# A change to a kernel

A Trainium2 kernel in Tile. Each change is traced through the code before it is run; then its result is given, and at the end why.

## The inputs

From the reference program:

~~~python
D_MODEL = 1024
BATCH = 1
SEQ = 1024
DEPTH = 1
D_PLE = 256
M_HEADS = 4
M_HEAD_DIM = 128
M_WIDTH = M_HEADS * M_HEAD_DIM
M_CONV = 5
M_CHUNK = 64
N_GATE = 4 * M_HEADS
A_HEADS = 8
A_KV_HEADS = 2
A_HEAD_DIM = 64
A_WIDTH = A_HEADS * A_HEAD_DIM
A_KV_WIDTH = A_KV_HEADS * A_HEAD_DIM
A_GROUP = A_HEADS // A_KV_HEADS
WINDOW = 128
A_BLOCK = 128
MIX_WIDTH = M_WIDTH + A_WIDTH
IN_WIDTH = 4 * M_WIDTH + N_GATE + A_WIDTH + 2 * A_KV_WIDTH
D_FF = ((-(-8 * D_MODEL // 3) + 255) // 256) * 256
ALPHA = (2 * DEPTH) ** 0.25
BETA = (8 * DEPTH) ** -0.25
LN_EPS = 1e-5
MH_EPS = 1e-6
kernel_name = "hybrid_mlstm_swa_deepnorm_encoder"
_first_inputs = setup_inputs
_narrow_inputs = setup_inputs
~~~

The reference program's inputs, by name, type and shape:

~~~text
x: float32 [1, 1024, 1024]
p: float32 [1, 1, 1024, 256]
w_in: float32 [1, 1024, 2832]
b_gate: float32 [1, 16]
conv_w: float32 [1, 5, 1024]
conv_b: float32 [1, 1024]
mlstm_norm_g: float32 [1, 512]
attn_sink: float32 [1, 8]
w_out: float32 [1, 1024, 1024]
ln1_g: float32 [1, 1024]
ln1_b: float32 [1, 1024]
w_ffn_in: float32 [1, 1024, 5632]
w_ffn_out: float32 [1, 2816, 1024]
ln2_g: float32 [1, 1024]
ln2_b: float32 [1, 1024]
w_ple_gate: float32 [1, 1024, 1024]
w_ple_proj: float32 [1, 256, 1024]
~~~

## The kernel

This version passes the check below. Parts that the changes do not touch are left out, as marked.

~~~python
from contextlib import ExitStack
import concourse.bass as bass
import concourse.tile as tile
from concourse import mybir
from concourse._compat import with_exitstack
F32 = mybir.dt.float32
F32R = mybir.dt.float32r
AF = mybir.ActivationFunctionType
ALU = mybir.AluOpType
AX = mybir.AxisListType
PSUM = bass.MemoryType.PSUM
DRAM = bass.MemoryType.DRAM
P = 128
D = 1024
S = 1024
KT = D // P
NT = S // P
MH = 4
AH = 8
FT = 22
ALPHA = 2.0 ** 0.25
LN_EPS = 1e-5
MH_EPS = 1e-6
BIG = 1e30
C0W = 272
RA = (1, 3, 1)
RM = 2.0
NPL = 2
@with_exitstack
def hybrid_layer(
    ctx: ExitStack,
    tc: tile.TileContext,
    xT, xn, pT, wc0, wqk, waq, wv, wo, wout, wffi, wffo, wpg, wpp,
    cols, bgate, sinkr, ln1g, ln1b, ln2g, ln2b, identd, nrd, maskd,
    out,
):
    nc = tc.nc
    pe, act, dve, pool = nc.tensor, nc.scalar, nc.vector, nc.gpsimd
    const = ctx.enter_context(tc.tile_pool(name="const", bufs=1))
    xp = ctx.enter_context(tc.tile_pool(name="xp", bufs=1))
    yp = ctx.enter_context(tc.tile_pool(name="yp", bufs=1))
    wp = ctx.enter_context(tc.tile_pool(name="wp", bufs=1))
    pj = ctx.enter_context(tc.tile_pool(name="pj", bufs=3, space=PSUM))
    dr = ctx.enter_context(tc.tile_pool(name="dr", bufs=1, space=DRAM))
    NX = 16
# ... lines 46 to 49 left out
    def section_sb(name):
        scope_s.close()
        cur["wk"] = scope_s.enter_context(tc.tile_pool(name="wk" + name, bufs=1, reuse_waits="tile"))
    def section_ps(name, psum):
        scope_p.close()
        cur["ps"] = scope_p.enter_context(tc.tile_pool(name="ps" + name, bufs=1, space=PSUM, reuse_waits="tile"))
        cur["psn"] = psum
    def section(name, psum):
        section_sb(name)
        section_ps(name, psum)
    def W(shape, dt, name, bufs=1, tag=None):
        return cur["wk"].tile(shape, dt, name=name, tag=tag or name, bufs=bufs)
    def X(shape, dt, name):
        return xp.tile(shape, dt, name=name, tag="X", bufs=NX)
    def Y(shape, dt, name):
        return yp.tile(shape, dt, name=name, tag="Y", bufs=8)
    def bank(name, tag):
        return cur["ps"].tile([P, 512], F32, name=name, tag=tag, bufs=cur["psn"][tag])
    def pjb(name):
        return pj.tile([P, 512], F32, name=name, tag="pj")
    def flat(t):
        return t.rearrange("p a b -> p (a b)")
    def split(dst_hi, dst_lo, src, eng_lo=None):
        act.copy(dst_hi, src)
        if eng_lo == "halves":
            for c in range(2):
                cs = slice(c * 512, c * 512 + 512)
                pool.tensor_tensor(dst_lo[:, cs], src[:, cs], dst_hi[:, cs].bitcast(F32), ALU.subtract)
            return
        (eng_lo or pool).tensor_tensor(dst_lo, src, dst_hi.bitcast(F32), ALU.subtract)
    def load_w(src, shape, name, eng_lo=None, raw=None):
        if raw is None:
            raw = wp.tile([P] + shape, F32, name="raw_" + name, tag="raw", bufs=2)
        nc.sync.dma_start(raw, src)
        hi = wp.tile([P] + shape, F32R, name="hi_" + name, tag="whi", bufs=4)
        lo = wp.tile([P] + shape, F32R, name="lo_" + name, tag="wlo", bufs=4)
        f = flat if len(shape) == 2 else (lambda t: t)
        split(f(hi), f(lo), f(raw), eng_lo)
        return hi, lo
    last = {}
    def mm3(o, ah, al, bh, bl, start, stop, goes_on=False):
        pe.matmul(o, ah, bh, start=start, stop=False, skip_group_check=goes_on)
        pe.matmul(o, ah, bl, start=False, stop=False, skip_group_check=goes_on)
        last["mm"] = pe.matmul(o, al, bh, start=False, stop=stop, skip_group_check=goes_on)
    fillers, running, done = [], [], set()
    def until(name):
        while name not in done:
            fill(1)
    def fill(n):
# ... lines 99 to 114 left out
    def fillr():
        owed[0] += RM
        fill(int(owed[0]))
        owed[0] -= int(owed[0])
    def drain(n=0):
        while len(fillers) + len(running) > n:
            fill(1)
    def filler(load, body):
        st = {}
        def once():
            if "w" not in st:
                st["w"] = load()
        return {"load": once, "body": lambda: body(st["w"])}
    def proj_T(src, name, evac):
        def body(w):
            wh, wl = w
            for hf in range(2):
                o = pjb("pj_" + name)
                for kt in range(KT):
                    kp, j = divmod(kt, 2)
                    mm3(o, wh[:, kt, :], wl[:, kt, :], xh[kp, hf][:, j, :], xl[kp, hf][:, j, :], kt == 0, kt == KT - 1)
                    yield 1
                evac(o, hf)
            done.add(name)
        return filler(lambda: load_w(src, [8, P], name), body)
    section("S", {"c": 5})
    one_c = const.tile([P, 1], F32, name="one_c")
# ... lines 142 to 144 left out
    c0_cuts = [(0, 2), (2, 5), (5, 8)]
    def load_x(kp, hf, eng_lo, halves=False):
        raw = W([P, 2, 512], F32, f"xraw{kp}{hf}", 11, "xraw")
        h = X([P, 2, 512], F32R, f"xh{kp}{hf}")
# ... lines 149 to 154 left out
        def half(j):
            nc.sync.dma_start(raw[:, j, :], xT[kp, hf][:, j, :])
            split(h[:, j, :], l[:, j, :], raw[:, j, :], eng_lo)
        return half
    def load_c0(i):
        a, b = c0_cuts[i]
        raw = W([P, b - a, C0W], F32, f"c0raw{i}", 11, "xraw")
# ... lines 162 to 164 left out
        hi = wp.tile([P, b - a, C0W], F32R, name="hi_c00", tag="whi", bufs=4)
        lo = wp.tile([P, b - a, C0W], F32R, name="lo_c00", tag="wlo", bufs=4)
        c0.append((hi, lo))
        def part(j):
            nc.sync.dma_start(raw[:, j, :], wc0[:, j, :])
            split(hi[:, j, :], lo[:, j, :], raw[:, j, :], dve)
        return part
    def c0_at(kt):
        for i, (a, b) in enumerate(c0_cuts):
            if a <= kt < b:
                return c0[i][0][:, kt - a, :], c0[i][1][:, kt - a, :]
    def xs(kt, t):
        hf, tt = divmod(t, 4)
        kp, j = divmod(kt, 2)
        s = slice(tt * P, (tt + 1) * P)
        return xh[kp, hf][:, j, s], xl[kp, hf][:, j, s]
    first = [load_c0(0)] + [load_x(0, hf, dve, True) for hf in range(2)]
    for j in range(2):
        for piece in first:
# ... lines 184 to 192 left out
    ident = const.tile([P, P], F32, name="ident")
    nc.sync.dma_start(ident, identd)
    bg = const.tile([P, 16], F32, name="bg")
    nc.sync.dma_start(bg, bgate.to_broadcast([P, 16]))
    colt = const.tile([P, 8, 8], F32, name="colt")
    nc.sync.dma_start(colt, cols)
    snk = const.tile([P, 4, 2], F32, name="snk")
    nc.sync.dma_start(snk.rearrange("p a b -> p (a b)"), sinkr.to_broadcast([P, 8]))
    mhalf = const.tile([P, 4], F32, name="mhalf")
    dve.memset(mhalf, -0.5)
    nsnk = const.tile([P, 4, 2], F32, name="nsnk")
# ... lines 204 to 206 left out
        def evac(o, hf):
            if hf == 0:
                q2[j] = [Y([P, S], F32R, f"q2_{j}_{i}") for i in range(2)]
                biasd[j] = W([P, 2, 384], F32, "bias", 1)
                for i in range(2):
                    dve.tensor_scalar(biasd[j][:, i, :], nr, float(2.0 ** -(j + 4 * i + 1)), None, ALU.mult)
            cs = slice(hf * 512, hf * 512 + 512)
            for i in range(2):
                src = o[i * 64:i * 64 + 64, :]
                act.activation(q2[j][i][0:64, cs], src, AF.Copy, scale=0.125)
                dve.scalar_tensor_tensor(q2[j][i][64:128, cs], src, 0.125, q2[j][i][0:64, cs].bitcast(F32), ALU.mult, ALU.subtract)
        return proj_T(waq[j], f"aq{j}", evac)
    qk = {}
    def qk_tile(ct):
        def evac(o, hf):
            if hf == 0:
                pre = qk["pre", ct] = prep.tile([P, S + 4], F32, name="pre", tag="pre")
# ... lines 224 to 238 left out
    for kt in range(KT):
# ... lines 240 to 246 left out
    prep = scope_c.enter_context(tc.tile_pool(name="prep", bufs=1, reuse_waits="tile"))
# ... lines 248 to 252 left out
    GI = W([P, 2, MH, NT], F32, "GI")
    GF = W([P, 2, MH, NT], F32, "GF")
# ... lines 255 to 265 left out
    for hf in range(2):
# ... lines 267 to 327 left out
    mc = gB[:G64, 280:284]
# ... lines 329 to 335 left out
    mwd = dr.tile([2, MH, NT, 2, P], F32, name="mwd")
# ... lines 337 to 347 left out
    gcol = const.tile([P, 4, 64], F32, name="gcol")
# ... lines 349 to 352 left out
    mixa = dr.tile([2, 2, 2, P, S], F32, name="mixa")
    vd = dr.tile([NT, P, 512], F32, name="vd")
    vu = []
    for kp in range(4):
        raw = wp.tile([P, 2, 512], F32, name=f"vraw{kp}", tag="raw", bufs=2)
# ... lines 358 to 360 left out
    def v_tile(t):
        def body(w):
            o = pjb("pn_v")
            for kt in range(KT):
                ah, al = xs(kt, t)
                kp, j = divmod(kt, 2)
                mm3(o, ah, al, vu[kp][0][:, j, :], vu[kp][1][:, j, :], kt == 0, kt == KT - 1)
                yield 1
            vo = W([P, 512], F32, "vo", 1)
            act.copy(vo, o)
            nc.sync.dma_start(vd[t], vo)
        return filler(lambda: None, body)
    ed, etd, opd = {}, {}, {}
    def span(n):
        k0, k1 = max(0, n - 1), min(NT, n + 2)
        return k0, k1, (k1 - k0) * P
    def scores(j, n):
        until(f"aq{j}")
        k0, k1, L = span(n)
# ... lines 380 to 400 left out
        k0, k1, L = span(n)
# ... lines 402 to 413 left out
        k0, k1, L = span(n)
# ... lines 415 to 447 left out
    def o_tile(h):
        def evac(o, hf):
            if hf == 0:
                sod[h] = Y([P, S], F32, f"so{h}")
            act.activation(sod[h][:, hf * 512:hf * 512 + 512], o, AF.Sigmoid)
        return proj_T(wo[h], f"o{h}", evac)
    hsd = {}
    def mlstm_head(h):
# ... lines 456 to 463 left out
        for hf in range(2):
# ... lines 465 to 497 left out
        for hf in range(2):
# ... lines 499 to 520 left out
            for cc in range(4):
# ... lines 522 to 524 left out
                for d in range(2):
                    no_c = c == (0, 7)[d]
                    o = nd[:, d * 129:d * 129 + 129]
                    pe.matmul(o, pw[d][:, cc, :], va, start=True, stop=no_c)
                    if not no_c:
                        pe.matmul(o, qw[d][:, cc, :], Cs[d][:, c, :], start=False, stop=True)
                ndv = nd[:, 0:258].rearrange("p (d e) -> p d e", e=129)
                den = W([P, 2, 2], F32, "den", 4)
                dve.tensor_copy(den[:, 0, :], ndv[:, :, 128])
                dve.scalar_tensor_tensor(den[:, 1, :], den[:, 0, :], -1.0, den[:, 0, :], ALU.mult, ALU.max)
                dve.tensor_tensor(den[:, 1, :], den[:, 1, :], cFL.rearrange("p (d x) -> p d x", d=2)[:, :, h * 8 + c], ALU.max)
                dve.reciprocal(den[:, 1, :], den[:, 1, :])
                act.activation(hs[:, cc, :], ndv[:, 0, 0:128], AF.Copy, scale=den[:, 1, 0:1])
                dve.scalar_tensor_tensor(hs[:, cc, :], ndv[:, 1, 0:128], den[:, 1, 1:2], hs[:, cc, :], ALU.mult, ALU.add)
                dve.bn_stats(bs[:, cc, :], hs[:, cc, :])
                dve.bn_aggr(mv[:, cc, :], bs[:, cc, :])
                fillr()
            rs = W([P, 4], F32, "rs", 2)
            dve.tensor_scalar(rs, mv[:, :, 1], MH_EPS, None, ALU.add)
            pool.tensor_tensor(rs, rs, mhalf, ALU.pow)
            for cc in range(4):
                dve.tensor_scalar(hs[:, cc, :], hs[:, cc, :], mv[:, cc, 0:1], rs[:, cc:cc + 1], ALU.subtract, ALU.mult)
            hsd[h, hf] = hs
    def gated(h):
        until(f"o{h}")
        so = sod[h]
        for hf in range(2):
            hs = hsd[h, hf]
            tr = bank("tr", "ma")
            for cc in range(4):
                pe.transpose(tr[:, cc * P:(cc + 1) * P], hs[:, cc, :], ident)
            ss = so[:, hf * 512:hf * 512 + 512]
            dve.scalar_tensor_tensor(ss, tr, colt[:, h, 6:7], ss, ALU.mult, ALU.mult)
            fillr()
    def finish(h, hf):
        hp, hj = divmod(h, 2)
        if hj == 0:
            mh[hp, hf] = X([P, 2, 512], F32R, f"mh{hp}{hf}")
            ml[hp, hf] = X([P, 2, 512], F32R, f"ml{hp}{hf}")
        split(mh[hp, hf][:, hj, :], ml[hp, hf][:, hj, :], sod[h][:, hf * 512:hf * 512 + 512], dve)
    ya = [None] * NT
    stat, x1h, x1l = {}, {}, {}
    def out_proj(t, nh, kps, u, first):
        hf, tt = divmod(t, 4)
        s = slice(tt * P, (tt + 1) * P)
        o = pjb("yo")
        for kp in kps:
            for j in range(2):
                mm3(o, mh[kp, hf][:, j, s], ml[kp, hf][:, j, s], u[nh, kp][0][:, j, :], u[nh, kp][1][:, j, :],
                    kp == kps[0] and j == 0, kp == kps[1] and j == 1)
                yield 1
        ys = ya[t][:, nh * 512:nh * 512 + 512]
        if first:
            dve.scalar_tensor_tensor(ys, ys, ALPHA, o, ALU.mult, ALU.add)
        else:
            dve.tensor_tensor(ys, ys, o, ALU.add)
            if nh == 0:
                stat[t] = W([P, 2, 6], F32, "st1", 8)
            dve.bn_stats(stat[t][:, nh, :], ys)
    def load_wout(kps, eng):
        return {(nh, kp): load_w(wout[nh, kp], [2, 512], f"wo{nh}{kp}", eng) for nh in range(2) for kp in kps}
    def out_att(u):
        for jp in range(2):
            for hf in range(2):
                mh[2 + jp, hf] = X([P, 2, 512], F32R, f"mh{2 + jp}{hf}")
                ml[2 + jp, hf] = X([P, 2, 512], F32R, f"ml{2 + jp}{hf}")
                for q, dst in enumerate((mh, ml)):
                    nc.sync.dma_start(dst[2 + jp, hf].bitcast(F32), mixa[q, jp, :, :, hf * 512:hf * 512 + 512].rearrange("j p s -> p j s"))
        for nh in range(2):
            for t in range(NT):
                if nh == 0:
                    ya[t] = Y([P, D], F32, f"y{t}")
                    nc.sync.dma_start(ya[t], xn[t])
                yield from out_proj(t, nh, (2, 3), u, True)
    fillers += [qk_tile(2), qk_tile(3), qk_tile(4), qk_tile(5), o_tile(0), qk_tile(6), qk_tile(7), o_tile(1), o_tile(2), o_tile(3),
                filler(lambda: load_wout((2, 3), pool), out_att)]
    for h in range(MH):
        mlstm_head(h)
# ... lines 603 to 605 left out
        for hf in range(2):
            finish(h, hf)
    gated(MH - 1)
    for hf in range(2):
        finish(MH - 1, hf)
    drain()
    scope_s.close()
    scope_c.close()
    section("F", {"xt": 2, "fo": 3})
    def F4(shape, dt, name):
        return W(shape, dt, name, 16, "F4")
    g1a = F4([P, D], F32, "g1a")
    nc.sync.dma_start(g1a, ln1g.to_broadcast([P, D]))
    b1a = F4([P, D], F32, "b1a")
    nc.sync.dma_start(b1a, ln1b.to_broadcast([P, D]))
    def ln1_norm(t):
        y = ya[t]
        mv = W([P, 2], F32, "mv1", 3)
        rs = W([P, 2], F32, "rs1", 3)
        dve.bn_aggr(mv, stat[t])
        dve.tensor_scalar(rs[:, 0:1], mv[:, 1:2], LN_EPS, None, ALU.add)
        pool.tensor_tensor(rs[:, 0:1], rs[:, 0:1], mhalf[:, 0:1], ALU.pow)
        dve.scalar_tensor_tensor(rs[:, 1:2], mv[:, 0:1], -1.0, rs[:, 0:1], ALU.mult, ALU.mult)
        for nh in range(2):
            ys = y[:, nh * 512:nh * 512 + 512]
            act.activation(ys, ys, AF.Identity, scale=rs[:, 0:1], bias=rs[:, 1:2])
            dve.tensor_tensor(ys, ys, g1a[:, nh * 512:nh * 512 + 512], ALU.mult)
            pool.tensor_tensor(ys, ys, b1a[:, nh * 512:nh * 512 + 512], ALU.add)
        nc.sync.dma_start(yd[t], y)
    def ln1_tr(t):
        hf, tt = divmod(t, 4)
        s = slice(tt * P, (tt + 1) * P)
        y = ya[t]
        if tt == 0:
            for kp in range(4):
                x1h[kp, hf] = (F4 if hf == 0 else X)([P, 2, 512], F32R, f"x1h{kp}{hf}")
                x1l[kp, hf] = (F4 if hf == 0 else X)([P, 2, 512], F32R, f"x1l{kp}{hf}")
        for q in range(2):
            tb = bank("x1t", "xt")
            for kk in range(4):
                kt = q * 4 + kk
                pe.transpose(tb[:, kk * P:(kk + 1) * P], y[:, kt * P:(kt + 1) * P], ident)
            for kk2 in range(2):
                kp = q * 2 + kk2
                tv = tb[:, kk2 * 256:kk2 * 256 + 256].rearrange("p (a b) -> p a b", b=P)
                act.copy(x1h[kp, hf][:, :, s], tv)
                dve.tensor_tensor(x1l[kp, hf][:, :, s], tv, x1h[kp, hf][:, :, s].bitcast(F32), ALU.subtract)
    yd = dr.tile([NT, P, D], F32, name="yd")
    u = load_wout((0, 1), dve)
    for t in range(4):
        list(out_proj(t, 0, (0, 1), u, False))
    for t in range(NT):
        list(out_proj(t, 1, (0, 1), u, False))
        if t < 4:
            list(out_proj(t + 4, 0, (0, 1), u, False))
        ln1_norm(t)
        if t >= 1:
            ln1_tr(t - 1)
    NPR = FT // 2
    HB = {1: 0, 2: 1, 7: 2, 6: 3, 5: 4, 4: 5, 3: 6}
    SB = {7: 0, 3: 1, 5: 2, 6: 3}
    hb = [dr.tile([7, P, 2, 512], F32, name=f"hb{q}") for q in range((NPR + 1) // 2)]
    sb = [dr.tile([4, P, 2, 512], F32, name=f"sb{q}") for q in range((NPR + 1) // 2)]
    hy = {}
    def hidden(i):
        r, k = divmod(i, 2)
        if k == 0:
            hy[r] = Y([P, 2, 512], F32, f"ya{r}"), Y([P, 2, 512], F32, f"yb{r}")
        return hy[r][0][:, k, :], hy[r][1][:, 1 - k, :]
    def to_dram(dst, m0, r, src):
        n = src.shape[1]
        nc.sync.dma_start(dst[r // 2][m0:m0 + n, :, r % 2, :].rearrange("m p c -> p m c"), src)
    def hidden_sums(r):
        ta, tb = hy[r]
        b00, b10, b11, b01 = ta[:, 0, :], ta[:, 1, :], tb[:, 0, :], tb[:, 1, :]
        tc_, td = Y([P, 2, 512], F32, f"yc{r}"), Y([P, 2, 512], F32, f"yd{r}")
        for dst, x, y_ in ((tc_[:, 0, :], b01, b11), (tc_[:, 1, :], b00, tc_[:, 0, :]),
                           (td[:, 0, :], b01, b00), (td[:, 1, :], b10, tc_[:, 1, :])):
            dve.tensor_tensor(dst, x, y_, ALU.subtract)
        to_dram(hb, 0, r, ta)
        to_dram(hb, 2, r, tc_)
        to_dram(hb, 4, r, td)
        to_dram(hb, 6, r, tb[:, 0:1, :])
    def weight_sums(r):
        a0, a1 = X([P, 2, 512], F32, f"sa{r}"), X([P, 2, 512], F32, f"sb{r}")
        nc.sync.dma_start(a0, wffo[r, 0])
        nc.sync.dma_start(a1, wffo[r, 1])
        x00, x01, x10, x11 = a0[:, 0, :], a0[:, 1, :], a1[:, 0, :], a1[:, 1, :]
        dve.tensor_tensor(x00, x10, x00, ALU.subtract)
        dve.tensor_tensor(x10, x10, x11, ALU.add)
        dve.tensor_tensor(x11, x00, x11, ALU.add)
        dve.tensor_tensor(x01, x01, x11, ALU.subtract)
        to_dram(sb, 0, r, a0)
        to_dram(sb, 2, r, a1)
    def blk(k, hf):
        return [(x1h[2 * k + q, hf], x1l[2 * k + q, hf]) for q in range(2)]
    def f32(t):
        return t.bitcast(F32)
    def ffn_plain(i, w, hf):
        b = []
        for q in range(2):
            o = pjb("fi")
            for kt in range(KT):
                kp, j = divmod(kt, 2)
                mm3(o, w[q][0][:, kt, :], w[q][1][:, kt, :], x1h[kp, hf][:, j, :], x1l[kp, hf][:, j, :], kt == 0, kt == KT - 1)
            b.append(o)
        g = hd[i][hf]
        act.activation(g, b[0], AF.Silu)
        dve.tensor_tensor(g, g, b[1], ALU.mult)
    def plain_w(i):
        return [load_w(wffi[i, q], [8, P], f"fi{i}{q}", "halves") for q in range(2)]
    def staging(shape, name, tag="raw", bufs=2):
        return wp.tile(shape, F32, name=name, tag=tag, bufs=bufs)
    def diff(new, plus, minus, name, engs, stage):
        r = []
        for q in range(2):
            h, l = new([P, 2, 512], F32R, f"{name}h{q}"), new([P, 2, 512], F32R, f"{name}l{q}")
            t = flat(stage([P, 2, 512], f"{name}s{q}"))
            eng = engs[q]
            eng.tensor_tensor(t, flat(f32(plus[q][0])), flat(f32(minus[q][0])), ALU.subtract)
            eng.tensor_tensor(t, t, flat(f32(plus[q][1])), ALU.add)
            eng.tensor_tensor(t, t, flat(f32(minus[q][1])), ALU.subtract)
            act.copy(flat(h), t)
            dve.tensor_tensor(flat(l), t, flat(f32(h)), ALU.subtract)
            r.append((h, l))
        return r
    def wino_w(i):
        rg = wp.tile([P, 8, P], F32, name=f"rg{i}", tag="raw", bufs=2)
        nc.sync.dma_start(rg, wffi[i, 0])
        ru = wp.tile([P, 8, P], F32, name=f"ru{i}", tag="raw", bufs=2)
        nc.sync.dma_start(ru, wffi[i, 1])
        def pair(k):
            return (wp.tile([P, 8, P], F32R, name=f"a{k}h{i}", tag="whi", bufs=4),
                    wp.tile([P, 8, P], F32R, name=f"a{k}l{i}", tag="wlo", bufs=4))
        lo, up = slice(0, 4), slice(4, 8)
        def tmp(name):
            return W([P, 4, P], F32, f"{name}{i}", 2, "tmp")
        def halves(pr, sl, src):
            split(pr[0][:, sl, :], pr[1][:, sl, :], src, dve)
        p1 = pair(1)
        split(flat(p1[0]), flat(p1[1]), flat(rg), dve)
        s3, s2 = tmp("s3"), tmp("s2")
        (dve if i == NPL else pool).tensor_tensor(s3, ru[:, lo, :], rg[:, lo, :], ALU.subtract)
        (dve if i == NPL else pool).tensor_tensor(s2, s3, ru[:, up, :], ALU.add)
        p4, p2, p3 = pair(4), pair(2), pair(3)
        halves(p4, lo, s3)
        s4 = tmp("s4")
        pool.tensor_tensor(s4, rg[:, up, :], s2, ALU.subtract)
        halves(p2, lo, s2)
        halves(p2, up, s4)
        s1 = tmp("s1")
        pool.tensor_tensor(s1, ru[:, lo, :], ru[:, up, :], ALU.add)
        halves(p3, up, s1)
        halves(p3, lo, ru[:, up, :])
        return (p1, 0), (p1, 4), (p2, 4), (p3, 0), (p3, 4), (p2, 0), (p4, 0)
    us = {}
    def ffn_wino(i, w):
        r, k = divmod(i, 2)
        ha, hb_ = hidden(i)
        if k == 0:
            us[r] = X([P, 2, 512], F32, f"us{r}")
        u = us[r][:, k, :]
        def prod(m, o, first):
            (pr, k0), bb = w[m - 1], bs[m - 1]
            for kt in range(4):
                q, j = divmod(kt, 2)
                mm3(o, pr[0][:, k0 + kt, :], pr[1][:, k0 + kt, :], bb[q][0][:, j, :], bb[q][1][:, j, :],
                    first and kt == 0, kt == 3, not first)
        oa, ob, oc = bank("ma", "w"), pjb("mb"), bank("mc", "w")
        od = pjb("md") if i == NPL else None
        prod(1, oa, True)
        act.copy(ha, oa)
        prod(2, ob, True)
        add(ha, ha, ob)
        act.activation(ha, ha, AF.Silu)
        if od is not None:
            prod(3, od, True)
            prod(5, oc, True)
            act.copy(u, oc)
        prod(6, oa, False)
        act.copy(hb_, oa)
        if od is None:
            prod(5, oc, True)
            act.copy(u, oc)
        prod(7, oa, False)
        add(u, u, oa)
        if od is None:
            prod(3, oc, False)
            add(hb_, hb_, oc)
        else:
            add(hb_, hb_, od)
            add(hb_, hb_, oc)
        act.activation(hb_, hb_, AF.Silu)
        dve.tensor_tensor(hb_, hb_, u, ALU.mult)
        prod(4, oa, False)
        dve.tensor_tensor(ha, ha, oa, ALU.mult)
    def add(dst, x, y_, eng=None):
        (eng or dve).tensor_tensor(dst, x, y_, ALU.add)
    w = [plain_w(i) for i in range(NPL)]
    ln1_tr(7)
    hd = [hidden(i) for i in range(NPL)]
    ffn_plain(0, w[0], 0)
    t1 = diff(X, blk(0, 1), blk(0, 0), "t1", (dve, dve), staging)
    t3 = diff(F4, blk(0, 1), blk(1, 1), "t3", (pool, pool), lambda sh, n: F4(sh, F32, n))
    t2 = diff(X, blk(1, 1), t1, "t2", (dve, dve), lambda sh, n: F4(sh, F32, n))
    t4 = diff(F4, blk(1, 0), t2, "t4", (dve, pool), lambda sh, n: X(sh, F32, n))
    ffn_plain(0, w[0], 1)
    for i in range(1, NPL):
        for hf in (1, 0):
            ffn_plain(i, w[i], hf)
    section_ps("G", {"w": 5})
    b11, b21, b22 = blk(0, 0), blk(1, 0), blk(1, 1)
    bs = [b11, b21, b22, t4, t1, t2, t3]
    hidden_sums(0)
    summed = 0
    for i in range(NPL, FT):
        ffn_wino(i, wino_w(i))
        if i % 2:
            hidden_sums(i // 2)
        while summed < min(NPR, (i - NPL + 1) * 2 // 3):
            weight_sums(summed)
            summed += 1
    ya = []
    for t in range(NT):
        ya.append(Y([P, D], F32, f"x1{t}"))
        nc.sync.dma_start(ya[t], yd[t])
    MORDER = (1, 2, 7, 6, 5, 3, 4)
    AOF = {1: (0, 0), 2: (0, 1), 7: (1, 0), 6: (1, 0), 5: (0, 0), 3: (0, 1), 4: (1, 1)}
    BOF = {1: (0, 0), 2: (1, 0), 7: (0, 1), 6: (0, 1), 5: (0, 0), 3: (1, 1), 4: (1, 0)}
    ASUM = {7: ((1, 0), (1, 0), (0, 0), ALU.subtract), 6: ((1, 0), (1, 0), (1, 1), ALU.add),
            5: ((0, 0), (0, 0), (1, 0), ALU.add), 3: ((0, 1), (0, 1), (1, 0), ALU.subtract)}
    BSUM = {7: ((0, 1), (0, 1), (1, 1), ALU.subtract), 6: ((0, 1), (0, 0), (0, 1), ALU.subtract),
            5: ((0, 0), (1, 1), (0, 1), ALU.subtract), 4: ((1, 0), (1, 0), (0, 1), ALU.subtract)}
    def block_sum(raws, what, u, eng):
        if what is not None:
            (dst, x, y_, op), (r, nj) = what, u
            eng.tensor_tensor(raws[dst][r][:, :nj, :], raws[x][r][:, :nj, :], raws[y_][r][:, :nj, :], op)
    def piece(new, raw, nj, name, eng):
        h, l = new(name)
        act.copy(h[:, :nj, :], raw[:, :nj, :])
        eng.tensor_tensor(l[:, :nj, :], raw[:, :nj, :], f32(h[:, :nj, :]), ALU.subtract)
        return h, l
    def wpair(name):
        return [wp.tile([P, 2, 512], F32R, name=f"{name}{c}", tag=f"w{c}", bufs=4) for c in ("hi", "lo")]
    def fpair(name):
        return [F4([P, 2, 512], F32R, f"{name}{c}") for c in ("hi", "lo")]
    def run(o, units, tts=range(4)):
        for ui, (a, b, nj) in enumerate(units):
            for j in range(nj):
                for tt in tts:
                    s = slice(tt * P, (tt + 1) * P)
                    mm3(o[tt], b[0][:, j, s], b[1][:, j, s], a[0][:, j, :], a[1][:, j, :],
                        ui == 0 and j == 0, ui == len(units) - 1 and j == nj - 1)
    def temps(new, name):
        ts = [new([P, 2, 512], F32, f"{name}{i}") for i in range(2)]
        return [ts[tt // 2][:, tt % 2, :] for tt in range(4)]
    def yv(nh, hf, tt):
        return ya[hf * 4 + tt][:, nh * 512:nh * 512 + 512]
    def load_h(new, src, name, eng):
        a, b = new(name)
        for j in range(2):
            raw = W([P, 512], F32, f"r_{name}{j}", 2, "tmp")
            nc.sync.dma_start(raw, src[:, j, :])
            split(a[:, j, :], b[:, j, :], raw, eng)
        return a, b
    def load_raw(new, src, name):
        t = new([P, 2, 512], F32, name)
        nc.sync.dma_start(t, src)
        return t
    def embed(g, nh, hf, tt):
        act.activation(g, g, AF.Sigmoid)
        o = pjb("plp")
        s = slice(tt * P, (tt + 1) * P)
        for j in range(2):
            mm3(o, pu[hf][0][:, j, s], pu[hf][1][:, j, s], wu[nh][0][:, j, :], wu[nh][1][:, j, :], j == 0, j == 1)
        dve.tensor_tensor(g, g, o, ALU.mult)
        ys = yv(nh, hf, tt)
        dve.scalar_tensor_tensor(ys, ys, ALPHA, g, ALU.mult, ALU.add)
    def tmpg(name):
        return W([P, 512], F32, name, 2, "tmp")
    rawg = {}
    for (nh, k), new in (((0, 0), X), ((0, 1), X), ((1, 0), staging), ((1, 1), F4)):
        rawg[nh, k] = [load_raw((lambda sh, dt, n: staging(sh, n)) if new is staging else new, wpg[nh, 2 * k + q], f"wpg{nh}{k}{q}")
                       for q in range(2)]
    pu, wu = {}, {}
    gs = {}
    for m in MORDER:
        for q in range(2):
            block_sum(rawg, ASUM.get(m), (q, 2), (dve, pool)[q])
        units = [(piece(wpair, rawg[AOF[m]][q], 2, f"g{m}{q}", (dve, pool)[q]), bs[m - 1][q], 2) for q in range(2)]
        o = [bank(f"pg{m}{tt}", "w") for tt in range(4)]
        run(o, units)
        if m == 1:
            gs["c"] = temps(F4, "pc")
        if m == 2:
            wu[0] = load_h(fpair, wpp[0], "wpp0", dve)
            pu[0] = load_h(fpair, pT[0], "p0", dve)
        if m == 7:
            gs["v"] = temps(F4, "pv")
            pu[1] = load_h(fpair, pT[1], "p1", pool)
            wu[1] = load_h(lambda n: [X([P, 2, 512], F32R, f"{n}{c}") for c in ("hi", "lo")], wpp[1], "wpp1", pool)
        cs, vs = gs["c"], gs.get("v")
        for tt in range(4):
            if m == 1:
                act.copy(cs[tt], o[tt])
            elif m == 2:
                e = tmpg("e2")
# ... lines 913 to 924 left out
            elif m == 3:
                add(cs[tt], cs[tt], o[tt])
                embed(cs[tt], 0, 1, tt)
            else:
                add(vs[tt], vs[tt], o[tt])
                embed(vs[tt], 1, 0, tt)
    g2b = staging([P, D], "g2b")
    nc.sync.dma_start(g2b, ln2g.to_broadcast([P, D]))
    b2b = staging([P, D], "b2b")
    nc.sync.dma_start(b2b, ln2b.to_broadcast([P, D]))
    AW = {1: (0, 0), 2: (0, 1), 4: (1, 1)}
    cnt = [0]
    def new_pair(name):
        cnt[0] += 1
        return (wpair if cnt[0] % 3 == 0 else fpair)(name)
    def unit(m, q):
        nj = min(2, NPR - 2 * q)
        xa = X([P, 2, 512], F32, f"fa{m}{q}")
        if m in AW:
            nh, k = AW[m]
            nc.sync.dma_start(xa[:, :nj, :], wffo[2 * q:2 * q + nj, nh, :, k, :].rearrange("r p c -> p r c"))
        else:
            nc.sync.dma_start(xa[:, :nj, :], sb[q][SB[m]][:, :nj, :])
        xb = X([P, 2, 512], F32, f"fb{m}{q}")
        nc.sync.dma_start(xb[:, :nj, :], hb[q][HB[m]][:, :nj, :])
        return piece(new_pair, xa, nj, f"wo{m}{q}", dve), piece(new_pair, xb, nj, f"ho{m}{q}", dve), nj
    def run_out(o, units, first, tts=range(4)):
        for ui, (a, b, nj) in enumerate(units):
            for j in range(nj):
                for tt in tts:
                    s = slice(tt * P, (tt + 1) * P)
                    mm3(o[tt], b[0][:, j, s], b[1][:, j, s], a[0][:, j, :], a[1][:, j, :],
                        first and ui == 0 and j == 0, ui == len(units) - 1 and j == nj - 1, not first)
    def ffn_out():
        for t in range(NT):
            stat[t] = W([P, 2, 6], F32, "st2", 8)
        oa = [bank(f"oa{tt}", "w") for tt in range(4)]
        ob = None
        dst = {1: (0, 0), 2: (0, 0), 6: (0, 1), 5: (1, 1), 7: (1, 1), 3: (0, 1), 4: (1, 0)}
        for m in (1, 2, 6, 5, 7, 3, 4):
            if m in (2, 5):
                ob = [pjb(f"ob{m}{tt}") if tt < 3 else bank(f"ob{m}{tt}", "w") for tt in range(4)]
            o = ob if m in (2, 5, 3) else oa
            units = [unit(m, q) for q in range((NPR + 1) // 2)]
            first = m in (1, 2, 5)
            if m != 4:
                run_out(o, units, first)
            nh, hf = dst[m]
            for tt in range(4):
                if m == 4:
                    run_out(o, units, first, [tt])
                y, t = yv(nh, hf, tt), hf * 4 + tt
                add(y, y, o[tt])
# ... lines 978 to 989 left out
        for nh in range(2):
# ... lines 991 to 1000 left out
    def a(n):
        return np.asarray(inp[n], dtype=np.float32)
# ... lines 1003 to 1014 left out
    def nat(w):
        return w.reshape(4, 2, P, -1, 512).transpose(3, 0, 2, 1, 4)
# ... lines 1017 to 1041 left out
_ORDER = ["xT", "xn", "pT", "wc0", "wqk", "waq", "wv", "wo", "wout", "wffi", "wffo", "wpg", "wpp",
          "cols", "bgate", "sinkr", "ln1g", "ln1b", "ln2g", "ln2b", "identd", "nrd", "maskd"]
def kernel(**inputs):
# ... lines 1045 to 1049 left out
    for name in _ORDER:
        arr = lay[name]
        arrays[f"in_{name}_dram"] = arr
        args.append(nc.dram_tensor(f"in_{name}_dram", arr.shape, F32, kind="ExternalInput").ap())
    args.append(nc.dram_tensor("out_0_dram", (S, D), F32, kind="ExternalOutput").ap())
# ... lines 1055 to 1059 left out
~~~

## The check

Each version is built for the chip and then run in the instruction-level simulator with its race detector on. The run must end, and the outputs must be finite and agree with the reference within bounds. A version can fail by a data race, a semaphore race, a deadlock, NaN or inf, wrong values, a read of memory that it has not written, or a refusal by the build. The simulator fills memory that was never written with NaN and refuses most reads of bytes that still belong to an earlier tile. Tile gives a tile its slot at its first write; tiles of one tag take their slots in the order in which the code first writes them, while other ready work may be reordered; a deadlock over slots is found when the kernel is built.

## Change 1, to the kernel above

~~~diff
--- before.py
+++ after.py
@@ -25,7 +25,6 @@
 C0W = 272
 RA = (1, 3, 1)
 RM = 2.0
-NPL = 2
 @with_exitstack
 def hybrid_layer(
     ctx: ExitStack,
@@ -591,7 +590,7 @@
                 for q, dst in enumerate((mh, ml)):
                     nc.sync.dma_start(dst[2 + jp, hf].bitcast(F32), mixa[q, jp, :, :, hf * 512:hf * 512 + 512].rearrange("j p s -> p j s"))
         for nh in range(2):
-            for t in range(NT):
+            for t in (4, 5, 6, 7, 0, 1, 2, 3):
                 if nh == 0:
                     ya[t] = Y([P, D], F32, f"y{t}")
                     nc.sync.dma_start(ya[t], xn[t])
@@ -611,7 +610,7 @@
     drain()
     scope_s.close()
     scope_c.close()
-    section("F", {"xt": 2, "fo": 3})
+    section("F", {"w": 5})
     def F4(shape, dt, name):
         return W(shape, dt, name, 16, "F4")
     g1a = F4([P, D], F32, "g1a")
@@ -632,24 +631,61 @@
             dve.tensor_tensor(ys, ys, g1a[:, nh * 512:nh * 512 + 512], ALU.mult)
             pool.tensor_tensor(ys, ys, b1a[:, nh * 512:nh * 512 + 512], ALU.add)
         nc.sync.dma_start(yd[t], y)
+    def new_block(news, name):
+        return [(new([P, 2, 512], F32R, f"{name}h{q}"), new([P, 2, 512], F32R, f"{name}l{q}")) for q, new in enumerate(news)]
+    def tr_block(src, blk, tt, late=False):
+        s = slice(tt * P, (tt + 1) * P)
+        tb = pjb("x1s") if late else bank("x1t", "w")
+        for kk in range(4):
+            pe.transpose(tb[:, kk * P:(kk + 1) * P], src[:, kk * P:(kk + 1) * P], ident)
+        for q in range(2):
+            tv = tb[:, q * 256:q * 256 + 256].rearrange("p (a b) -> p a b", b=P)
+            act.copy(blk[q][0][:, :, s], tv)
+            dve.tensor_tensor(blk[q][1][:, :, s], tv, blk[q][0][:, :, s].bitcast(F32), ALU.subtract)
+    bx = {}
+    lohi = slice(0, 512), slice(512, 1024)
     def ln1_tr(t):
         hf, tt = divmod(t, 4)
-        s = slice(tt * P, (tt + 1) * P)
-        y = ya[t]
+        if t == 0:
+            bx["b11"], bx["b21"] = new_block((F4, F4), "b11"), new_block((F4, F4), "b21")
+        if t == 4:
+            bx["b22"] = new_block((F4, F4), "b22")
+        if hf == 0:
+            tr_block(ya[t][:, lohi[0]], bx["b11"], tt)
+            tr_block(ya[t][:, lohi[1]], bx["b21"], tt)
+        else:
+            tr_block(ya[t][:, lohi[1]], bx["b22"], tt)
+    def t_sums(tt):
+        y1, y2 = ya[tt], ya[tt + 4]
+        eng = dve if tt == 3 else pool
         if tt == 0:
-            for kp in range(4):
-                x1h[kp, hf] = (F4 if hf == 0 else X)([P, 2, 512], F32R, f"x1h{kp}{hf}")
-                x1l[kp, hf] = (F4 if hf == 0 else X)([P, 2, 512], F32R, f"x1l{kp}{hf}")
-        for q in range(2):
-            tb = bank("x1t", "xt")
-            for kk in range(4):
-                kt = q * 4 + kk
-                pe.transpose(tb[:, kk * P:(kk + 1) * P], y[:, kt * P:(kt + 1) * P], ident)
-            for kk2 in range(2):
-                kp = q * 2 + kk2
-                tv = tb[:, kk2 * 256:kk2 * 256 + 256].rearrange("p (a b) -> p a b", b=P)
-                act.copy(x1h[kp, hf][:, :, s], tv)
-                dve.tensor_tensor(x1l[kp, hf][:, :, s], tv, x1h[kp, hf][:, :, s].bitcast(F32), ALU.subtract)
+            bx["t1"], bx["t3"] = new_block((X, X), "t1"), new_block((X, X), "t3")
+        eng.tensor_tensor(y2[:, lohi[1]], y2[:, lohi[0]], y2[:, lohi[1]], ALU.subtract)
+        eng.tensor_tensor(y2[:, lohi[0]], y2[:, lohi[0]], y1[:, lohi[0]], ALU.subtract)
+        pool.tensor_tensor(y1[:, lohi[0]], y1[:, lohi[0]], y2[:, lohi[1]], ALU.subtract)
+        pool.tensor_tensor(y1[:, lohi[1]], y1[:, lohi[1]], y1[:, lohi[0]], ALU.subtract)
+        tr_block(y2[:, lohi[0]], bx["t1"], tt, tt == 3)
+        tr_block(y2[:, lohi[1]], bx["t3"], tt, tt == 3)
+    def t_sums_late():
+        bx["t2"], bx["t4"] = new_block((X, X), "t2"), new_block((F4, X), "t4")
+        for tt in range(4):
+            tr_block(ya[tt][:, lohi[0]], bx["t2"], tt, True)
+        for tt in range(4):
+            tr_block(ya[tt][:, lohi[1]], bx["t4"], tt, True)
+    def wino_w1(i, new):
+        rg, ru = new(f"rg{i}"), new(f"ru{i}")
+        nc.sync.dma_start(rg, wffi[i, 0])
+        nc.sync.dma_start(ru, wffi[i, 1])
+        p1 = w_pair(i, 1)
+        split(flat(p1[0]), flat(p1[1]), flat(rg), dve)
+        return rg, ru, p1
+    def w_pair(i, k):
+        return (wp.tile([P, 8, P], F32R, name=f"a{k}h{i}", tag="whi", bufs=4),
+                wp.tile([P, 8, P], F32R, name=f"a{k}l{i}", tag="wlo", bufs=4))
+    def raw8(name):
+        return wp.tile([P, 8, P], F32, name=name, tag="raw", bufs=2)
+    def raw8f(name):
+        return F4([P, 8, P], F32, name)
     yd = dr.tile([NT, P, D], F32, name="yd")
     u = load_wout((0, 1), dve)
     for t in range(4):
@@ -661,6 +697,12 @@
         ln1_norm(t)
         if t >= 1:
             ln1_tr(t - 1)
+        if t >= 6:
+            t_sums(t - 6)
+        if t == 3:
+            ws = [wino_w1(0, raw8), wino_w1(1, raw8f)]
+    ln1_tr(7)
+    t_sums(2)
     NPR = FT // 2
     HB = {1: 0, 2: 1, 7: 2, 6: 3, 5: 4, 4: 5, 3: 6}
     SB = {7: 0, 3: 1, 5: 2, 6: 3}
@@ -687,7 +729,7 @@
         to_dram(hb, 4, r, td)
         to_dram(hb, 6, r, tb[:, 0:1, :])
     def weight_sums(r):
-        a0, a1 = X([P, 2, 512], F32, f"sa{r}"), X([P, 2, 512], F32, f"sb{r}")
+        a0, a1 = F4([P, 2, 512], F32, f"sa{r}"), F4([P, 2, 512], F32, f"sb{r}")
         nc.sync.dma_start(a0, wffo[r, 0])
         nc.sync.dma_start(a1, wffo[r, 1])
         x00, x01, x10, x11 = a0[:, 0, :], a0[:, 1, :], a1[:, 0, :], a1[:, 1, :]
@@ -697,57 +739,20 @@
         dve.tensor_tensor(x01, x01, x11, ALU.subtract)
         to_dram(sb, 0, r, a0)
         to_dram(sb, 2, r, a1)
-    def blk(k, hf):
-        return [(x1h[2 * k + q, hf], x1l[2 * k + q, hf]) for q in range(2)]
     def f32(t):
         return t.bitcast(F32)
-    def ffn_plain(i, w, hf):
-        b = []
-        for q in range(2):
-            o = pjb("fi")
-            for kt in range(KT):
-                kp, j = divmod(kt, 2)
-                mm3(o, w[q][0][:, kt, :], w[q][1][:, kt, :], x1h[kp, hf][:, j, :], x1l[kp, hf][:, j, :], kt == 0, kt == KT - 1)
-            b.append(o)
-        g = hd[i][hf]
-        act.activation(g, b[0], AF.Silu)
-        dve.tensor_tensor(g, g, b[1], ALU.mult)
-    def plain_w(i):
-        return [load_w(wffi[i, q], [8, P], f"fi{i}{q}", "halves") for q in range(2)]
     def staging(shape, name, tag="raw", bufs=2):
         return wp.tile(shape, F32, name=name, tag=tag, bufs=bufs)
-    def diff(new, plus, minus, name, engs, stage):
-        r = []
-        for q in range(2):
-            h, l = new([P, 2, 512], F32R, f"{name}h{q}"), new([P, 2, 512], F32R, f"{name}l{q}")
-            t = flat(stage([P, 2, 512], f"{name}s{q}"))
-            eng = engs[q]
-            eng.tensor_tensor(t, flat(f32(plus[q][0])), flat(f32(minus[q][0])), ALU.subtract)
-            eng.tensor_tensor(t, t, flat(f32(plus[q][1])), ALU.add)
-            eng.tensor_tensor(t, t, flat(f32(minus[q][1])), ALU.subtract)
-            act.copy(flat(h), t)
-            dve.tensor_tensor(flat(l), t, flat(f32(h)), ALU.subtract)
-            r.append((h, l))
-        return r
-    def wino_w(i):
-        rg = wp.tile([P, 8, P], F32, name=f"rg{i}", tag="raw", bufs=2)
-        nc.sync.dma_start(rg, wffi[i, 0])
-        ru = wp.tile([P, 8, P], F32, name=f"ru{i}", tag="raw", bufs=2)
-        nc.sync.dma_start(ru, wffi[i, 1])
-        def pair(k):
-            return (wp.tile([P, 8, P], F32R, name=f"a{k}h{i}", tag="whi", bufs=4),
-                    wp.tile([P, 8, P], F32R, name=f"a{k}l{i}", tag="wlo", bufs=4))
+    def wino_w2(i, rg, ru, p1):
         lo, up = slice(0, 4), slice(4, 8)
         def tmp(name):
             return W([P, 4, P], F32, f"{name}{i}", 2, "tmp")
         def halves(pr, sl, src):
             split(pr[0][:, sl, :], pr[1][:, sl, :], src, dve)
-        p1 = pair(1)
-        split(flat(p1[0]), flat(p1[1]), flat(rg), dve)
         s3, s2 = tmp("s3"), tmp("s2")
-        (dve if i == NPL else pool).tensor_tensor(s3, ru[:, lo, :], rg[:, lo, :], ALU.subtract)
-        (dve if i == NPL else pool).tensor_tensor(s2, s3, ru[:, up, :], ALU.add)
-        p4, p2, p3 = pair(4), pair(2), pair(3)
+        pool.tensor_tensor(s3, ru[:, lo, :], rg[:, lo, :], ALU.subtract)
+        pool.tensor_tensor(s2, s3, ru[:, up, :], ALU.add)
+        p4, p2, p3 = w_pair(i, 4), w_pair(i, 2), w_pair(i, 3)
         halves(p4, lo, s3)
         s4 = tmp("s4")
         pool.tensor_tensor(s4, rg[:, up, :], s2, ALU.subtract)
@@ -757,78 +762,78 @@
         pool.tensor_tensor(s1, ru[:, lo, :], ru[:, up, :], ALU.add)
         halves(p3, up, s1)
         halves(p3, lo, ru[:, up, :])
-        return (p1, 0), (p1, 4), (p2, 4), (p3, 0), (p3, 4), (p2, 0), (p4, 0)
+        return {3: (p2, 4), 4: (p3, 0), 5: (p3, 4), 6: (p2, 0), 7: (p4, 0)}
     us = {}
-    def ffn_wino(i, w):
+    def prod(w, m, o, first):
+        (pr, k0), bb = w[m], bs[m]
+        for kt in range(4):
+            q, j = divmod(kt, 2)
+            mm3(o, pr[0][:, k0 + kt, :], pr[1][:, k0 + kt, :], bb[q][0][:, j, :], bb[q][1][:, j, :],
+                first and kt == 0, kt == 3, not first)
+    def wino_a(i, p1):
         r, k = divmod(i, 2)
         ha, hb_ = hidden(i)
         if k == 0:
             us[r] = X([P, 2, 512], F32, f"us{r}")
-        u = us[r][:, k, :]
-        def prod(m, o, first):
-            (pr, k0), bb = w[m - 1], bs[m - 1]
-            for kt in range(4):
-                q, j = divmod(kt, 2)
-                mm3(o, pr[0][:, k0 + kt, :], pr[1][:, k0 + kt, :], bb[q][0][:, j, :], bb[q][1][:, j, :],
-                    first and kt == 0, kt == 3, not first)
-        oa, ob, oc = bank("ma", "w"), pjb("mb"), bank("mc", "w")
-        od = pjb("md") if i == NPL else None
-        prod(1, oa, True)
+        w = {1: (p1, 0), 2: (p1, 4)}
+        oa, ob = bank("ma", "w"), pjb("mb")
+        prod(w, 1, oa, True)
         act.copy(ha, oa)
-        prod(2, ob, True)
+        prod(w, 2, ob, True)
         add(ha, ha, ob)
         act.activation(ha, ha, AF.Silu)
-        if od is not None:
-            prod(3, od, True)
-            prod(5, oc, True)
+        return ha, hb_, us[r][:, k, :], oa
+    def wino_b(i, w, ha, hb_, u, oa):
+        oc = bank("mc", "w")
+        if i == 0:
+            od = pjb("md")
+            prod(w, 3, od, True)
+            act.copy(hb_, od)
+            prod(w, 5, oc, True)
             act.copy(u, oc)
-        prod(6, oa, False)
-        act.copy(hb_, oa)
-        if od is None:
-            prod(5, oc, True)
+            add(hb_, hb_, oc)
+            t_sums_late()
+            bs[6], bs[4] = bx["t2"], bx["t4"]
+            prod(w, 6, oa, False)
+            add(hb_, hb_, oa)
+            prod(w, 7, oa, False)
+            add(u, u, oa)
+        else:
+            prod(w, 6, oa, False)
+            act.copy(hb_, oa)
+            prod(w, 5, oc, True)
             act.copy(u, oc)
-        prod(7, oa, False)
-        add(u, u, oa)
-        if od is None:
-            prod(3, oc, False)
-            add(hb_, hb_, oc)
-        else:
-            add(hb_, hb_, od)
+            prod(w, 7, oa, False)
+            add(u, u, oa)
+            prod(w, 3, oc, False)
             add(hb_, hb_, oc)
         act.activation(hb_, hb_, AF.Silu)
         dve.tensor_tensor(hb_, hb_, u, ALU.mult)
-        prod(4, oa, False)
+        prod(w, 4, oa, False)
         dve.tensor_tensor(ha, ha, oa, ALU.mult)
     def add(dst, x, y_, eng=None):
         (eng or dve).tensor_tensor(dst, x, y_, ALU.add)
-    w = [plain_w(i) for i in range(NPL)]
-    ln1_tr(7)
-    hd = [hidden(i) for i in range(NPL)]
-    ffn_plain(0, w[0], 0)
-    t1 = diff(X, blk(0, 1), blk(0, 0), "t1", (dve, dve), staging)
-    t3 = diff(F4, blk(0, 1), blk(1, 1), "t3", (pool, pool), lambda sh, n: F4(sh, F32, n))
-    t2 = diff(X, blk(1, 1), t1, "t2", (dve, dve), lambda sh, n: F4(sh, F32, n))
-    t4 = diff(F4, blk(1, 0), t2, "t4", (dve, pool), lambda sh, n: X(sh, F32, n))
-    ffn_plain(0, w[0], 1)
-    for i in range(1, NPL):
-        for hf in (1, 0):
-            ffn_plain(i, w[i], hf)
-    section_ps("G", {"w": 5})
-    b11, b21, b22 = blk(0, 0), blk(1, 0), blk(1, 1)
-    bs = [b11, b21, b22, t4, t1, t2, t3]
-    hidden_sums(0)
+    bs = {1: bx["b11"], 2: bx["b21"], 3: bx["b22"], 5: bx["t1"], 7: bx["t3"]}
+    w2 = {0: wino_w2(0, *ws[0])}
+    early = [wino_a(0, ws[0][2])]
+    t_sums(3)
+    early.append(wino_a(1, ws[1][2]))
     summed = 0
-    for i in range(NPL, FT):
-        ffn_wino(i, wino_w(i))
+    for i in range(FT):
+        if i > 1:
+            ws.append(wino_w1(i, raw8))
+            early.append(wino_a(i, ws[i][2]))
+        wino_b(i, w2[0] if i == 0 else wino_w2(i, *ws[i]), *early[i])
         if i % 2:
             hidden_sums(i // 2)
-        while summed < min(NPR, (i - NPL + 1) * 2 // 3):
+        while summed < min(NPR, (i - 1) * 2 // 3):
             weight_sums(summed)
             summed += 1
-    ya = []
-    for t in range(NT):
-        ya.append(Y([P, D], F32, f"x1{t}"))
-        nc.sync.dma_start(ya[t], yd[t])
+    ya = [None] * NT
+    def reload(ts, new):
+        for t in ts:
+            ya[t] = new([P, D], F32, f"x1{t}")
+            nc.sync.dma_start(ya[t], yd[t])
     MORDER = (1, 2, 7, 6, 5, 3, 4)
     AOF = {1: (0, 0), 2: (0, 1), 7: (1, 0), 6: (1, 0), 5: (0, 0), 3: (0, 1), 4: (1, 1)}
     BOF = {1: (0, 0), 2: (1, 0), 7: (0, 1), 6: (0, 1), 5: (0, 0), 3: (1, 1), 4: (1, 0)}
@@ -883,27 +888,38 @@
         dve.scalar_tensor_tensor(ys, ys, ALPHA, g, ALU.mult, ALU.add)
     def tmpg(name):
         return W([P, 512], F32, name, 2, "tmp")
+    def ypair(name):
+        return [Y([P, 2, 512], F32R, f"{name}{c}") for c in ("hi", "lo")]
+    def xpair(name):
+        return [X([P, 2, 512], F32R, f"{name}{c}") for c in ("hi", "lo")]
     rawg = {}
-    for (nh, k), new in (((0, 0), X), ((0, 1), X), ((1, 0), staging), ((1, 1), F4)):
-        rawg[nh, k] = [load_raw((lambda sh, dt, n: staging(sh, n)) if new is staging else new, wpg[nh, 2 * k + q], f"wpg{nh}{k}{q}")
-                       for q in range(2)]
+    def load_gate(nh, k, new):
+        rawg[nh, k] = [load_raw(new, wpg[nh, 2 * k + q], f"wpg{nh}{k}{q}") for q in range(2)]
+    load_gate(0, 0, F4)
+    load_gate(0, 1, lambda shape, dt, name: staging(shape, name))
+    load_gate(1, 0, X)
     pu, wu = {}, {}
     gs = {}
     for m in MORDER:
+        if m == 2:
+            load_gate(1, 1, F4)
+            wu[0] = load_h(ypair, wpp[0], "wpp0", dve)
+            pu[0] = load_h(ypair, pT[0], "p0", dve)
+            reload(range(4), Y)
+        if m == 6:
+            reload(range(4, 8), X)
+        if m == 5:
+            pu[1] = load_h(xpair, pT[1], "p1", pool)
+            wu[1] = load_h(xpair, wpp[1], "wpp1", pool)
         for q in range(2):
             block_sum(rawg, ASUM.get(m), (q, 2), (dve, pool)[q])
-        units = [(piece(wpair, rawg[AOF[m]][q], 2, f"g{m}{q}", (dve, pool)[q]), bs[m - 1][q], 2) for q in range(2)]
+        units = [(piece(wpair, rawg[AOF[m]][q], 2, f"g{m}{q}", (dve, pool)[q]), bs[m][q], 2) for q in range(2)]
         o = [bank(f"pg{m}{tt}", "w") for tt in range(4)]
         run(o, units)
         if m == 1:
             gs["c"] = temps(F4, "pc")
-        if m == 2:
-            wu[0] = load_h(fpair, wpp[0], "wpp0", dve)
-            pu[0] = load_h(fpair, pT[0], "p0", dve)
         if m == 7:
             gs["v"] = temps(F4, "pv")
-            pu[1] = load_h(fpair, pT[1], "p1", pool)
-            wu[1] = load_h(lambda n: [X([P, 2, 512], F32R, f"{n}{c}") for c in ("hi", "lo")], wpp[1], "wpp1", pool)
         cs, vs = gs["c"], gs.get("v")
         for tt in range(4):
             if m == 1:
~~~

### Trace

**Step 1. The diff in order.**
- `NPL` is removed.
- `out_att` visits tokens 4..7, then 0..3; this touches Y order only.
- Section F's PSUM becomes `{"w": 5}`.
- New `new_block`, `tr_block`, `ln1_tr`, `t_sums`, `t_sums_late` touch F4, X, pj and w.
- New `wino_w1`, `w_pair`, `raw8`, `raw8f` touch raw, F4, whi and wlo.
- The norm loop gains `t_sums(0)`, `t_sums(1)` and `ws` at t == 3; `ln1_tr(7)` and `t_sums(2)` follow after the loop.
- `weight_sums` moves from X to F4.
- The plain FFN and `diff` go; `wino_w2`, `wino_a`, `wino_b` replace them; `bs` becomes a dict.
- `ya` is reloaded by `reload`, half in Y and half in X; gate loads and `pu`/`wu` change pools.

**Step 2. Names.** Is `NPL`, `hd`, `blk` or the `fo` tag still used? The printed uses are all deleted. The old code replaced `fo` with `{"w": 5}` before the gate phase. `w_pair` is defined before the loop that calls `wino_w1`, and `add` before the first `wino_a`. `bs[m]` now has keys 1..7 without an offset, and both readers (`prod`, the gate loop) use `m` directly.

**Step 3. PSUM.** pj has 3 banks and w has 5, total 8. `bank("x1t", "w")` and the late `pjb("x1s")` are both [P, 512] F32, one bank each. The transposes take F32 input and F32 `ident`.

**Step 4. Algebra of the sums.** The old terms were t1 = b12−b11, t3 = b12−b22, t2 = b22−t1, t4 = b21−t2. In `t_sums`, y2 high = y2lo−y2hi = b12−b22 = t3. Then y2 low = b12−b11 = t1. Then y1 low = b11−t3 = b22−t1 = t2, and y1 high = b21−t2 = t4. The mapping 5:t1, 7:t3, 6:t2, 4:t4 matches the old list `[b11, b21, b22, t4, t1, t2, t3]` at m−1.

**Step 5. Are `ya` tiles overwritten while still needed?**
- t = 6: `t_sums(0)` changes ya[0] and ya[4]. Their `ln1_tr` ran at t = 1 and t = 5, and `yd[t]` was sent in `ln1_norm`; Tile orders the overwrite behind these reads.
- t = 7: ya[1] and ya[5]; `ln1_tr(5)` ran at t = 6.
- After the loop: ya[2] and ya[6], transposed at t = 3 and t = 7.
- `t_sums(3)` follows `ln1_tr(7)`.

All projections of each tile are done by its norm. The pool operations touch SBUF only.

**Step 6. Products.** For i = 0: hb = P3+P5, then plus (P1+P6); u = P5+(P1+P6+P7). Otherwise hb = P1+P6, u = P5+P1+P6+P7, and then hb gains P5+P3. These are the old sums. `oa` ends as P1+P6+P7+P4 for `ha`. `oa` stays in its own bank, so another bank's start flag does not clear it: the Trainium skill, PSUM page, confines the clear to the bank written. `t_sums_late` sets `bs[6]` and `bs[4]` before `prod(w, 6, ...)`. `bs[5]` is complete because `t_sums(3)` precedes `wino_b(0)`. Blocks 0 and 1 now use the weight layout already used for blocks 2..21.

**Step 7. whi and wlo, four slots each.** `u` takes four in order (0,0), (0,1), (1,0), (1,1). At t = 3, `out_proj(7, 0)` ends the use of u[0,*], so p1(0) and p1(1) fit. After t = 7, u[1,*] frees two for p4(0) and p2(0). p3(0) is a fifth tile, and its first write in `wino_w2(0)` is traced before `wino_a(0)`, the last reader of p1(0). Is that a cycle? Products 1 and 2 need p1(0), b11, b21, a w bank and a pj bank; none needs p3. p3 is read only by products 4 and 5. The tmp tiles held by p3's splits are not wanted by `wino_a`. The blocked writes can stand aside while ready matmuls go ahead, so the slot frees. For i = 1, p4(1) comes after `wino_b(0)`, and later trips hold p1, p4, p2, p3.

**Step 8. raw.** rg0 and ru0 fill the two slots from t = 3 until `wino_w2(0)`; nothing else asks for raw between. i = 1 uses F4, and i = 2 asks after both are released.

**Step 9. F4, 16 slots.** g1a and b1a make 2, b11 and b21 make 10, rg1 and ru1 make 12, b22 makes 16. t4's first pair needs 2: g1a and b1a are free after norm 7. `weight_sums(0)` first comes at i = 3 (4//3 = 1), using the slots of rg1 and ru1. At i = 18, 34//3 = 11, so all sums are made by the last trip. Gate: 14 lasting plus gate(0,0) is 16. After m = 1, b11 frees 4: cs takes 2 and gate(1,1) 2. After m = 2, b21 frees 4 and vs takes 2.

**Step 10. X, 16 slots.** At t = 6, t1 and t3 need 8. The eight attention tiles are dead, and the hf = 0 mlstm tiles too. If a slot still belongs to an hf = 1 tile, its reader `out_proj(7, 1)` does not need t1. Then us0, t2 (4) and t4's second pair (2) give 15, and us1 gives 16; each later us follows an earlier release. Gate: 14 plus gate(1,0) is 16. At m = 6 the reload of ya[4..7] needs 4, which t3 freed at m = 7. At m = 5, pu[1] and wu[1] need 4, which t2 freed at m = 6. In `ffn_out`, twelve slots remain for transient `xa`, `xb`.

**Step 11. Y, 8 slots.** The order is ya[4], 5, 6, 7, 0, 1, 2, 3. hy[0] needs two, before `t_sums_late`; ya[4] and ya[5] are released by `t_sums(0)` and `t_sums(1)`. yc0 and yd0 take the next two, hy[1] the slots of ya[0] and ya[1] after the late transposes. The gate phase uses 4 for pu[0], wu[0] and 4 for ya[0..3].

**Step 12. First use of reloaded data.** Printed uses: m = 3 embeds (0, 1) and m = 4 embeds (1, 0), both after all loads. The m = 2 load precedes its evacuation. The branches for m = 7, 6 and part of m = 2 and 5 are left out, as is the end of `ffn_out`; no fault is charged to them. The X tile [P, D] has the same 4096 bytes per partition as [P, 2, 512].

**Step 13. Forecast.** No step leaves an unordered access, an unwritten operand or a wrong term. The riskiest new access is p3(0)'s first write over p1(0)'s slot. It closes because `prod(w, 1, oa, True)` and `prod(w, 2, ob, True)` depend on nothing behind p3. The remaining doubt lies in slot scheduling and in the unprinted gate branches. The version is expected to pass.

Verdict before the run: it passes the check (chance of passing: 84 in 100).

### Result

The version passed the check.

## Why change 1 passed

A near version deadlocked:

~~~text
DeadlockException: Deadlock detected!
Tile g2b_8787 (needed by I-8788, InstDMACopy from kernel.py::936) is waiting for a slot of tag 'raw' of pool 'wp' (bufs=2); all of that tag's slots are held by wpg100_8103, wpg101_8105.
Tile wpg010_8099 (needed by I-8100, InstDMACopy from kernel.py::877) is waiting for a slot of tag 'X' of pool 'xp' (bufs=16); all of that tag's slots are held by t1h0_4768, t1h1_4770, t1l0_4769, t1l1_4771, t2h0_5036, t2h1_5038, t2l0_5037, t2l1_5039, t3h0_4772, t3h1_4774, t3l0_4773, t3l1_4775, t4h1_5042, t4l1_5043, wpg000_8095, wpg001_8097.
[cut]
~~~

From that version to this one (the hunks that bear on the fault; 3 others are left out):

~~~diff
--- before.py
+++ after.py
@@ -830,8 +830,9 @@
             weight_sums(summed)
             summed += 1
-    ya = []
-    for t in range(NT):
-        ya.append(Y([P, D], F32, f"x1{t}"))
-        nc.sync.dma_start(ya[t], yd[t])
+    ya = [None] * NT
+    def reload(ts, new):
+        for t in ts:
+            ya[t] = new([P, D], F32, f"x1{t}")
+            nc.sync.dma_start(ya[t], yd[t])
     MORDER = (1, 2, 7, 6, 5, 3, 4)
     AOF = {1: (0, 0), 2: (0, 1), 7: (1, 0), 6: (1, 0), 5: (0, 0), 3: (0, 1), 4: (1, 1)}
@@ -888,11 +889,27 @@
     def tmpg(name):
         return W([P, 512], F32, name, 2, "tmp")
+    def ypair(name):
+        return [Y([P, 2, 512], F32R, f"{name}{c}") for c in ("hi", "lo")]
+    def xpair(name):
+        return [X([P, 2, 512], F32R, f"{name}{c}") for c in ("hi", "lo")]
     rawg = {}
-    for (nh, k), new in (((0, 0), X), ((0, 1), X), ((1, 0), staging), ((1, 1), F4)):
-        rawg[nh, k] = [load_raw((lambda sh, dt, n: staging(sh, n)) if new is staging else new, wpg[nh, 2 * k + q], f"wpg{nh}{k}{q}")
-                       for q in range(2)]
+    def load_gate(nh, k, new):
+        rawg[nh, k] = [load_raw(new, wpg[nh, 2 * k + q], f"wpg{nh}{k}{q}") for q in range(2)]
+    load_gate(0, 0, F4)
+    load_gate(0, 1, lambda shape, dt, name: staging(shape, name))
+    load_gate(1, 0, X)
     pu, wu = {}, {}
     gs = {}
     for m in MORDER:
+        if m == 2:
+            load_gate(1, 1, F4)
+            wu[0] = load_h(ypair, wpp[0], "wpp0", dve)
+            pu[0] = load_h(ypair, pT[0], "p0", dve)
+            reload(range(4), Y)
+        if m == 6:
+            reload(range(4, 8), X)
+        if m == 5:
+            pu[1] = load_h(xpair, pT[1], "p1", pool)
+            wu[1] = load_h(xpair, wpp[1], "wpp1", pool)
         for q in range(2):
             block_sum(rawg, ASUM.get(m), (q, 2), (dve, pool)[q])
@@ -902,11 +919,6 @@
         if m == 1:
             gs["c"] = temps(F4, "pc")
-        if m == 2:
-            wu[0] = load_h(fpair, wpp[0], "wpp0", dve)
-            pu[0] = load_h(fpair, pT[0], "p0", dve)
         if m == 7:
             gs["v"] = temps(F4, "pv")
-            pu[1] = load_h(fpair, pT[1], "p1", pool)
-            wu[1] = load_h(lambda n: [X([P, 2, 512], F32R, f"{n}{c}") for c in ("hi", "lo")], wpp[1], "wpp1", pool)
         cs, vs = gs["c"], gs.get("v")
         for tt in range(4):
~~~

Slots in the gate phase could most easily have broken it. The 14 X slots of t1, t2, t3 and half of t4 leave two.

In the near version `wpg000` and `wpg001` took those two, and the message shows `wpg010` waiting for X. That tile is the operand of m = 2. The first X block to end its use is t3, read at m = 7. Likely (the message is cut) m = 7 could not go first because its four `w` banks follow those of m = 2 in one tag of five. `g2b` waiting on `raw`, held by `wpg100` and `wpg101`, is then a consequence.

Here `load_gate(0, 0, F4)` fills F4 to 16, the `staging` lambda puts gate (0, 1) in `raw`, and `load_gate(1, 0, X)` fills X to 16. The operands of m = 1 and m = 2 thus need no release by a later product. `load_gate(1, 1, F4)` follows b11's last read at m = 1. `reload(range(4, 8), X)` follows t3's at m = 7, and `xpair` at m = 5 follows t2's at m = 6. The `raw` pair ends at m = 3, so `g2b` gets its slot.

The rule is the Tile rule: first writes of a tag take slots in code order, and a full tag waits for a release.

The trace in hindsight. The forecast was right. Steps 9 and 10 decided it: 14 + 2 = 16 in F4 and in X, then releases of 4 after m = 1, 7 and 6; the recount agrees. Step 8 ends `raw` before the gate phase, so the pair for gate (0, 1) and the wait of `g2b` were never counted. Step 13 names p3(0) as riskiest, while the near run failed at the gate loads. Step 6 rests on the left-out layout for blocks 0 and 1, step 12 on left-out evacuations, step 7 on a guess about scheduling. The pass settles these doubts for the build and the simulator; a chip run is not run.

To carry over. When gate or reload tiles move between slot pools, list for each tag the tiles still live and check that the next operand's slot does not wait on a product that needs that operand or is held behind one that does, as by the order of the `w` banks.
